# A change to a kernel

A Trainium2 kernel in raw Bass. Each change is traced through the code before it is run; then its result is given, and at the end why.

## The inputs

From the reference program:

~~~python
D_MODEL = 1024
BATCH = 1
SEQ = 256
DEPTH = 1
HEAD_DIM = 64
RWKV_HEADS = 8
RWKV_WIDTH = RWKV_HEADS * HEAD_DIM
MOBA_HEADS = 8
MOBA_WIDTH = MOBA_HEADS * HEAD_DIM
DECAY_LORA = 64
AAA_LORA = 64
GATE_LORA = 160
MOBA_BLOCK = 256
MOBA_TOPK = 3
Q_CHUNK = 64
ROT_DIM = HEAD_DIM // 4
ROPE_THETA = 500000.0
D_FF = 2816
CONV_WIDTH = 3
NORM_EPS = 1e-6
GN_EPS = 64e-5
N_BRANCH = 2
RWKV_IN = 3 * RWKV_WIDTH + DECAY_LORA + AAA_LORA + GATE_LORA
MOBA_IN = 3 * MOBA_WIDTH
GATE_IN = N_BRANCH * D_MODEL
IN_COLS = RWKV_IN + MOBA_IN + GATE_IN
DEPTH_2 = 2
CHUNK = 64
Q_BLOCK = 128
N_MIXERS = 2
N_HEADS = 16
D_ATT = N_HEADS * HEAD_DIM
SSM_GROUP = 16
D_SSM = D_MODEL
N_GROUPS = D_SSM // SSM_GROUP
STATE = 64
_FF_RAW = -(-8 * D_MODEL // 3)
D_FF_2 = -(-_FF_RAW // 256) * 256
N_FOX = (DEPTH_2 + 1) // 2
N_S5 = DEPTH_2 // 2
EPS = 1e-6
DT_MIN = 1e-3
DT_MAX = 1e-1
_drawn_inputs = setup_inputs
def setup_inputs(seed=0):
    out = dict(first_inputs(seed))
    for name, value in second_inputs(seed + 1).items():
        if name != "x":
            out[name + "_2"] = value
    return out
def setup_inputs(seed=0):
    import zlib
    import numpy as np
    out = dict(_drawn_inputs(seed))
    spreads = {}
    factors = {'w_decay_up': 5.408,
     'rwkv_ln_g': 5.681,
     'rwkv_ln_b': 4.033,
     'q_norm_g': 8.0,
     'k_norm_g': 8.0,
     'ffn_conv_b': 3.472,
     'fox_q_gain_2': 4.602,
     'fox_k_gain_2': 4.59,
     's5_lam_re_2': 8.0,
     's5_c_re_2': 2.684,
     's5_c_im_2': 2.681,
     'mix_post_gain_2': 2.981,
     'ffn_pre_gain_2': 2.71,
     'ffn_post_gain_2': 3.9}
    for name, (base, spread) in spreads.items():
        noise = np.random.default_rng([zlib.crc32(name.encode()), seed]).standard_normal(out[name].shape)
        drawn = base * np.exp(spread * noise) if base else spread * noise
        out[name] = jnp.asarray(drawn.astype(out[name].dtype))
    for name, factor in factors.items():
        out[name] = (out[name] * factor).astype(out[name].dtype)
    return out
~~~

## The kernel

This version passes the check below. Parts that the changes do not touch are left out, as marked.

~~~python
from contextlib import ExitStack
import numpy as np
import concourse.bass as bass
from concourse import mybir
ALU = mybir.AluOpType
ACT = mybir.ActivationFunctionType
F32 = mybir.dt.float32
F32R = mybir.dt.float32r
BF16 = mybir.dt.bfloat16
I32 = mybir.dt.int32
AX = mybir.AxisListType.X
P = 128
S = 256
# ... lines 14 to 113 left out
def order_of_work():
# ... lines 115 to 145 left out
    def stream(name, nk, acts, after=None, banks=None):
# ... lines 147 to 150 left out
        def use(n, kp, j, sub, done):
# ... lines 152 to 154 left out
            emit("product", name, n, k, j, banks[j].name, acts.name, acts.k0, first, last, done,
                 both_sides(acts.tok[k])[j], banks[j].free if first else ())
# ... lines 157 to 220 left out
    def to_acts(src, ready, acts, nk, gain=None, k0=0, extra=(), kbs=None):
        for kb in kbs or range(nk // 2):
            b, p, k = bank(), new(), k0 + 2 * kb
            emit("to_acts", p, src, kb, acts.name, acts.k0 + k, gain and (gain[0], gain[1] + k), b.name, b.free,
                 [kb_of(ready[j], kb) for j in range(2)], extra)
            acts.tok[k] = acts.tok[k + 1] = ("lo_of", p, 1)
            if gain is not None:
                acts.tok[k] = ("lo_of", p, 0)
# ... lines 229 to 247 left out
    def flat(ready):
        return tuple(e for part in ready for e in part) if isinstance(ready, list) else (ready,)
# ... lines 250 to 260 left out
    def take(dst, name, j, c0, w, func, b, extra=()):
        assert norm["tok"] is not None
        emit("take", dst, name, j, c0, w, func, b.name, norm["tok"], extra)
# ... lines 264 to 292 left out
    def heads_T(src, dst, nt_, ready, gain=None, extra=(), kbs=None):
# ... lines 294 to 299 left out
        return tuple(toks)
# ... lines 301 to 352 left out
    def take_z(name, dst, w, mu0):
        tiles = [(i, min(P, w - i * P)) for i in range((w + P - 1) // P)]
        done = ()
        for kb in range(0, len(tiles), 2):
# ... lines 357 to 360 left out
            zb_free[ib] = tuple(("z", name, kb, sub) for sub in range(n))
# ... lines 362 to 461 left out
    attention("m", 8, qk_t, tuple(("take", "mv", j) for j in range(2)), fill)
# ... lines 463 to 545 left out
    def residual(stage, names, nk, acts, first, between=None):
# ... lines 547 to 549 left out
        banks = whole(stream(names[0], nk, acts))
# ... lines 551 to 554 left out
        whole(stream(names[1], nk, acts, {(0, TAIL - 1): lambda b_: add(1, 0, b_), (1, 1): lambda b_: first(),
# ... lines 556 to 562 left out
    def conv_tiles(i, n, a_dst, a_name, ca, b_dst, b_name, cb):
        held = {}
        def across(u):
            held[u] = (bank(), bank())
            for part, b, dst, name, c0 in ((0, held[u][0], a_dst, a_name, ca), (1, held[u][1], b_dst, b_name, cb)):
                b.held = True
                emit("conv_T", i, u, part, dst, name, c0, b.name, b.free)
# ... lines 570 to 608 left out
    x2_all = tuple(e for j in range(2) for c in range(2) for e in x2[j][c])
# ... lines 610 to 613 left out
    def postnorm(names, nk, acts, then=None, begun=None, beside_tail=lambda banks: None):
# ... lines 615 to 633 left out
        banks = whole(begun or stream(names[0], nk, acts))
# ... lines 635 to 638 left out
        banks = whole(stream(names[1], nk, acts, {(0, 0): beside_tail, (0, 1): biases, (0, TAIL - 1): half_way, (1, 2): lambda b_: first()}))
        take_in(1, 1, banks)
        close(1)
        gain_free[0] = tuple(("post_times", i, c, j) for c in range(2) for j in range(2))
        norm["h"] = tuple(("post", i, c, j) for c in range(2) for j in range(2))
# ... lines 644 to 671 left out
    def forget_gates():
# ... lines 673 to 678 left out
        emit("forget_mm", b.name, b.free, tuple(e for k in range(8) for e in both_sides(main.tok[k])))
# ... lines 680 to 765 left out
    fox_ready = tuple(qk_t) + (("forget_q",), ("forget_part", 2), ("chead",))
    attention("f", 16, fox_ready, tuple(("take", f"fv{c}", j) for c in range(2) for j in range(2)), step4, q_o)
# ... lines 768 to 772 left out
    x3_all = tuple(e for j in range(2) for c in range(2) for e in x3[j][c])
# ... lines 774 to 848 left out
    def drive(m_):
        bs = [bank() for _ in range(4)]
        emit("drive", m_, [b.name for b in bs], [b.free for b in bs], tuple(u_t[m_]))
# ... lines 852 to 859 left out
    def near(m_, banks):
# ... lines 861 to 889 left out
    emit("s5_scan", 0)
    near(0, si_banks)
    u_t[1].extend(heads_T("h", "uT", 8, us_ready, kbs=[2, 3]))
    emit("s5_add", 2)
    emit("s5_scan", 1)
    drive(1)
    emit("s5_add", 3)
    emit("s5_states", 0)
    emit("s5_scan", 2)
    emit("s5_states", 1)
    emit("s5_scan", 3)
    emit("s5_states", 2)
    emit("s5_states", 3)
    turn(4)
    emit("s5_add", 4)
    emit("s5_far", 0, [b.name for b in y_banks[0]])
    near(1, banks)
    turn(5)
    emit("s5_add", 5)
    turn(6)
    turn(7)
    split_next()
    parts(0)
    parts(1)
    emit("s5_scan", 4)
    emit("s5_add", 6)
    emit("s5_scan", 5)
    emit("s5_add", 7)
    emit("s5_states", 4)
    split_next()
    emit("s5_scan", 6)
    emit("s5_states", 5)
    sg = [stream("sg0", 8, main, banks=si_banks)]
    next(sg[0])
    next(sg[0])
    emit("s5_scan", 7)
    emit("s5_states", 6)
    b2 = [bank() for _ in range(2)]
    for b in b2:
        b.held = True
    sg.append(stream("sg1", 8, main, banks=b2))
    next(sg[1])
    emit("s5_states", 7)
    next(sg[1])
    emit("s5_far", 1, [b.name for b in y_banks[1]])
    parts(2)
    parts(3)
    def sigmoids(c, banks):
        for j in range(2):
            emit("glu_gate", c, j, banks[j].name)
            banks[j].free = (("glu_gate", c, j),)
            banks[j].held = False
    def gated(kb):
        b = bank()
        emit("glu", kb, b.name, b.free)
        b.free = (("glu_y", kb),)
        main.tok[2 * kb] = main.tok[2 * kb + 1] = ("glu_lo", kb)
    sigmoids(0, whole(sg[0]))
    next(sg[1])
    gated(0)
    gated(1)
    sigmoids(1, whole(sg[1]))
    soon.append(lambda: (gated(2), gated(3)))
    x5, second = postnorm(["so0", "so1"], 8, main, ("ffn_pre", 8))
    x6, _ = swiglu(1, second)
    for c in range(2):
        for j in range(2):
            emit("store", c, j, x6[j][c])
    return order
class Tiles:
    pass
def place(nc, ctx):
    t = Tiles()
    def sb(name, shape, dt=F32, stack=ctx):
        return stack.enter_context(nc.sbuf_tensor(name, shape, dt))
    t.st = sb("st", [P, 64])
    t.vec = sb("vec", [P, NVEC])
    with ExitStack() as s0:
        t.raw = [sb(f"raw{i}", [P, 1024], F32, s0) for i in range(NR)]
    t.wlo = [sb(f"wlo{i}", [P, 1024], F32R) for i in range(NR)]
# ... lines 970 to 976 stand in the diff
    t.eps = sb("eps", [P, 4])
    t.nt = sb("nt", [P, 4, 64])
    sb("to_a_multiple_of_512", [P, 16])
    t.bank = {}
    for kind in "wt":
        for i in range(4):
            t.bank[kind, i] = ctx.enter_context(nc.psum_tensor(f"{kind}ps{i}", [P, 512], F32))
    t.acts = {"a": (a_hi, a_lo)}
    with ExitStack() as s1:
        arena = sb("arena", [P, 101 * 256], F32, s1)
        def view(kb, n):
            at0 = int(round(kb * 256))
            return arena[:, at0:at0 + n]
        def halves(kb, n=1024):
            return view(kb, n).rearrange("p (j c) -> p j c", j=2)
        def quarters(kb, n=1024):
            return view(kb, n).rearrange("p (t s) -> p t s", t=4)
        t.yb, t.gates = halves(0), halves(4, 4096)
        t.mq, t.mk, t.mqT, t.mkT, t.mv = halves(4), halves(8), quarters(12), quarters(16), halves(20)
        t.mprob = [view(24, 384), view(25.5, 384)] + [sb(f"mprob{i}", [P, 384], F32, s1)[:, :] for i in (2, 3)]
        t.mprobT = [view(42, 384), sb("mprobT1", [P, 384], F32, s1)[:, :]]
        t.sq = view(30, 512)
        t.rt = view(32, 512).rearrange("p (a n) -> p a n", a=4)
        t.qkg = sb("qkg", [P, 4, 64], F32, s1)
        t.posi = sb("posi", [P, 2], I32, s1)
        t.rope = sb("rope", [P, 6, 2, 8], F32, s1)
        t.mrs = sb("mrs", [P, 32], F32, s1)
        t.mss = t.st[:, 8:40].rearrange("p (i j h) -> p i j h", i=2, j=2)
        t.mrr = t.mrs[:, :].rearrange("p (i j h) -> p i j h", i=2, j=2)
        t.zr, t.zk, t.zv = (quarters(52 + 4 * i) for i in range(3))
        t.lor = view(64, 768).rearrange("p (t s) -> p t s", t=3)
        t.zt = halves(67)
        t.zb = [view(kb, 514).rearrange("p (k s) -> p k s", k=2) for kb in (71, 73.25)]
        t.AR = t.h[:, :, :].rearrange("p j c -> p (j c)").rearrange("p (t c a s) -> p t c a s", t=4, c=2, a=2)
        t.btl, t.ktl = (view(kb, 1024).rearrange("p (t c s) -> p t c s", t=4, c=2) for kb in (28, 32))
        t.Vt = view(36, 1024).rearrange("p (c n) -> p c n", c=2)
        t.Bt, t.Kt = view(40, 512), view(42, 512)
        t.bon, t.gg = quarters(44), quarters(48)
        t.cs = view(76, 1032).rearrange("p (n s) -> p n s", n=8)
        t.Wp = view(80.25, 1032).rearrange("p (n s) -> p n s", n=8)
        t.Wn = view(84.5, 1024).rearrange("p (n s) -> p n s", n=8)
        t.av, t.kk, t.tm = quarters(88.5), quarters(92.5), quarters(96.5)
        t.wlora = view(36, 1024)
        t.wda, t.wgu = t.wlora[:, 0:512], t.wlora[:, 512:1024]
        t.wg2 = view(40, 512)[0:32, :]
        t.r8 = sb("r8", [8, S], F32, s1)
        t.fac = sb("fac", [P, 2, 4], F32, s1)
        t.mmx, t.mnb = sb("mmx", [P, 4, 2], F32, s1), sb("mnb", [P, 4, 2], F32, s1)
        t.msum = sb("msum", [P, 2, 8], F32, s1)
        t.wp1 = t.Wp[:, :, 1:P + 1].rearrange("p (t c) s -> p t c s", t=4)
        t.wp0 = t.Wp[:, :, 0:P].rearrange("p (t c) s -> p t c s", t=4)
        t.wn = t.Wn[:, :, :].rearrange("p (t c) s -> p t c s", t=4)
        t.Sm = view(52, 4096).rearrange("p (h a s) -> p h a s", h=8, a=4)
        t.TT = view(72, 1024).rearrange("p (h s) -> p h s", h=8)
        t.M1 = view(76, 512).rearrange("p (h s) -> p h s", h=8)
        t.Ao = [[view(kb, 512).rearrange("p (h s) -> p h s", h=4) for kb in pair] for pair in ((80, 82), (68, 70))]
        t.RU, t.U = view(84, 512), view(86, 512)
        t.S0 = view(88, 256).rearrange("p (t v) -> p t v", t=4)
# ... lines 1035 to 1041 stand in the diff
        t.aT = [sb(f"aT{i}", [P, 2, S], F32, s3) for i in range(2)]
        t.cv = [sb(f"cv{i}", [P, 2, S], F32, s3) for i in range(2)]
    t.gain = sb("gain0", [P, D])
    t.sqj = sb("sqj", [P, 512])
    with ExitStack() as s4:
        t.fq, t.fk, t.fv, t.fgt = (sb(name, [P, 2, D], F32, s4) for name in ("fq", "fk", "fv", "fgt"))
        t.wf = sb("wf", [P, 8, 16], F32, s4)
        t.wfh, t.wfl = sb("wfh", [P, 8, 8, 16], F32R, s4), sb("wfl", [P, 8, 8, 16], F32R, s4)
        t.fprob = [sb(f"fprob{i}", [P, 384], F32, s4)[:, :] for i in range(4)]
        t.fprobT = [sb(f"fprobT{i}", [P, 384], F32, s4)[:, :] for i in range(2)]
        t.fc = sb("fc", [16, 4, S], F32, s4)
        t.cqt = sb("cqt", [P, 2, 16], F32, s4)
        t.frs = sb("frs", [P, 2, 16], F32, s4)
        t.fmx, t.fnb = sb("fmx", [P, 4, 2], F32, s4), sb("fnb", [P, 4, 2], F32, s4)
        t.fgq = sb("fgq", [P, 1], F32, s4)
        t.cparts = sb("cparts", [P, S], BF16, s4)
        t.chead = sb("chead", [P, 16], BF16, s4)
        t.cone = sb("cone", [P, 16], F32, s4)
        t.fss, t.frr = sb("fss", [P, 64], F32, s4), sb("frr", [P, 64], F32, s4)
        t.fs4 = t.fss[:, :].rearrange("p (i j h) -> p i j h", i=2, j=2)
        t.fr4 = t.frr[:, :].rearrange("p (i j h) -> p i j h", i=2, j=2)
        t.fqT, t.fkT = sb("fqT", [P, 8, S], F32, s4), sb("fkT", [P, 8, S], F32, s4)
    with ExitStack() as s6:
        rot = sb("rot", [P, 4096], F32, s6)
        t.ct, t.stb = (rot[:, 2048 * i:2048 * i + 2048].rearrange("p (i j) -> p i j", i=32) for i in range(2))
        t.tmp512 = [rot[:, 512 * i:512 * i + 512] for i in range(4)]
        t.tmp1024 = [rot[:, 1024 * i:1024 * i + 1024].rearrange("p (k g) -> p k g", k=8) for i in range(4)]
        t.pr = sb("pr", [P, 16, 32], F32, s6)
        t.bt = [sb(f"bt{i}", [P, 8, 2, P], F32, s6) for i in range(4)]
        rdc = sb("rdc", [P, 1024], F32, s6)
        t.rd = [rdc[:, 512 * i:512 * i + 512] for i in range(2)]
        old = CON_AT["bones"]
        t.cc = [sb("cc0", [P, 32, 2, 16], F32, s6)] + [a.rearrange("p (i r c) -> p i r c", i=32, r=2) for a in (t.con[:, old:old + 1024], rdc[:, :])]
        t.bT = [a.rearrange("p (k r c) -> p k r c", k=2, r=2) for a in (t.con[:, old + 1024:old + 1536], t.sqj[:, :])]
        t.eye4 = t.con[:, old + 1536:old + 1568]
        t.skip = t.con[:, old + 1568:old + 1824].rearrange("p (k c) -> p k c", k=8)
        with ExitStack() as s5:
            hidden("f1", s5)
        over = sb("over", [P, 11264], F32, s6)
        t.cp = [over[:, c0:c0 + 3072].rearrange("p (i r k c) -> p i r k c", i=16, r=2, k=3) for c0 in (0, 5632)]
        t.cp3 = over[:, 3072:5120].rearrange("p (i r c) -> p i r c", i=32, r=2)
        t.near = [over[:, c0:c0 + 384].rearrange("p (k d c) -> p k d c", k=4, d=3) for c0 in (5120, 10752)]
        t.uT = over[:, 8704:10752].rearrange("p (k s) -> p k s", k=8)
    with ExitStack() as s5:
        hidden("f2", s5)
    t.sg = [t.h[:, :, 512 * i:512 * (i + 1)] for i in range(2)]
    t.src = {"x": t.x, "h": t.h, "yb": t.yb, "fq": t.fq, "fk": t.fk, "sg0": t.sg[0], "sg1": t.sg[1], "mq": t.mq, "mk": t.mk}
    t.dst = {"mq": t.mq, "mk": t.mk, "mv": t.mv, "zt": t.zt, "gates": t.gates, "at0": t.at[0], "at1": t.at[1], "sg0": t.sg[0], "sg1": t.sg[1],
             "fq": t.fq, "fk": t.fk, "fv": t.fv, "fgt": t.fgt, "h": t.h}
    t.turned = {"mqT": t.mqT, "mkT": t.mkT, "fqT": t.fqT, "fkT": t.fkT, "uT": t.uT}
    t.z = {"lor": t.lor, "zk": t.zk, "zr": t.zr, "zv": t.zv}
    return t
def vcol(t, name, i=0, rows=P):
    return t.vec[0:rows, VEC_AT[name] + i:VEC_AT[name] + i + 1]
def vcols(t, name, n):
    return t.vec[:, VEC_AT[name]:VEC_AT[name] + n]
def const(t, name, n):
    return t.con[:, CON_AT[name]:CON_AT[name] + n]
def heads(ap, n):
    return ap.rearrange("p (h d) -> p h d", h=n)
def wide(ap, n):
    return ap.unsqueeze(2).to_broadcast([ap.shape[0], ap.shape[1], n])
def by2(ap):
    return ap.rearrange("p (k s) -> p k s", k=2)
def by4(ap):
    return ap.rearrange("p (h s) -> p h s", h=4)
def over4(ap):
    return ap.unsqueeze(1).to_broadcast([P, 4, P])
def s5_unit(t, n):
    m_, q = n // 4, n % 4
    flat = t.bt[q][:, :, :, :].rearrange("p k r g -> p (k r g)")[:, 1024 * m_:1024 * m_ + 1024]
    a, b = (flat[:, 512 * i:512 * i + 512].rearrange("p (k r j) -> p k r j", k=4, r=2) for i in range(2))
    tt = slice(16 * m_ + q, 16 * m_ + q + 13, 4)
    cosines, sines = (x[:, tt, :].unsqueeze(2).to_broadcast([P, 4, 2, 64]) for x in (t.ct, t.stb))
    return a, b, flat, cosines, sines, tt
def sync_program(eng, nc, t, s, m, A, out, order):
    sp = Waiter(eng)
    do = {}
    def part(f):
        do[f.__name__] = f
        return f
    def wait_all(events):
        for e in events:
            sp.wait_ge(*m.at(*e))
    def fetch(dst, src, sem, *event):
        nc.sync.dma_start(dst, src).then_inc(m.done(sem, *event, by=16), 16)
    @part
    def ident_load():
        fetch(t.con[:, 0:P], A["ident"], s.ident, "ident")
    @part
    def vec_load():
        fetch(t.vec[:, :], A["vec"], s.con, "con")
    @part
    def x_load(c):
        cols = slice(c * 512, (c + 1) * 512)
        for j in range(2):
            fetch(t.x[:, j, cols], A["x"][j * P:(j + 1) * P, cols], s.x[c, j], "x_in", c, j)
    @part
    def tables():
        fetch(t.con[:, P:NCON], A["con"], s.tab, "con_rest")
        fetch(t.maskw[:, :], A["mask"], s.tab, "tab")
    @part
    def load(n):
        name, kp, w = SLABS[n]
        if n >= NR:
            sp.wait_ge(*m.at("slab", n - NR))
        fetch(t.raw[n % NR][:, 0:2 * w], A["w_" + name][kp], s.raw[n % NR], "raw", n)
    @part
    def moba_loads():
        fetch(t.qkg[:, :, :], A["qkg"], s.att, "gains")
        fetch(t.posi[:, :], A["posi"], s.att, "moba_in")
    @part
    def lora_loads():
        fetch(t.wlora, A["wlora"], s.lora, "wlora")
        fetch(t.wg2, A["wg2"], s.lora, "lora")
    @part
    def load_gain(i, free):
        wait_all(free)
        fetch(t.gain[:, :], A["post"][i:i + 1, :].to_broadcast([P, D]), s.gain, "post_gain", i)
    @part
    def fox_start(x2):
        wait_all(x2)
        fetch(t.wf[:, :, :], A["wf"], s.wf, "wf")
    @part
    def s5_loads(x3):
# ... lines 1167 to 1178 left out
def scalar_program(eng, nc, t, s, m, A, order):
# ... lines 1180 to 1200 left out
    def to_acts(p, src, kb, acts, k, gain, b, freed, ready, extra):
        hi = t.acts[acts][0]
# ... lines 1203 to 1212 left out
    def turn_side(p, j, kb, gname, g0, b, freed, ready):
        hi = t.acts["a"][0]
# ... lines 1215 to 1224 left out
    def take(dst, name, j, c0, w, func, b, r, extra):
# ... lines 1226 to 1229 left out
        activate(t.dst[dst][:, j, c0:c0 + w], t.bank[b][:, 0:w], f, scale=t.st[:, 2 + j:3 + j]).then_inc(m.done(s.act_out, "take", name, j), 1)
# ... lines 1231 to 1363 left out
    def y_scale(kb, b, freed):
        act.wait_ge(*m.at("y", kb))
        act.wait_ge(*m.at("grp", "g3", 1))
        activate(t.acts["a"][0][:, 4 + 2 * kb:6 + 2 * kb, :], t.Y[:, 2 * kb:2 * kb + 2, :], ACT.Copy).then_inc(m.done(s.act_out, "y_hi", kb), 1)
# ... lines 1368 to 1377 left out
    def conv_hi(i, u):
        k = 4 * i + 2 * u
        act.wait_ge(*m.at("conv_gate", i, u))
        activate(t.acts["f0"][0][:, k:k + 2, :], t.cv[u][:, :, :], ACT.Copy).then_inc(m.done(s.act_out, "conv_hi", i, u), 1)
# ... lines 1382 to 1459 left out
    def c_spread(k):
        act.wait_ge(*m.at("c_power", k))
        act.wait_ge(*m.at("slab", SLABS.index(("0dn1", 5, 512))))
        for g in range(2):
            rows, cols = slice(64 * g, 64 * g + 64), slice(16 * g, 16 * g + 16)
            for m_ in range(2):
                activate(t.cp[m_][rows, :, :, k, cols], t.cc[k][rows, 16 * m_:16 * m_ + 16, :, :], ACT.Copy).then_inc(
# ... lines 1467 to 1474 left out
    def k_table(m_, b):
        act.wait_ge(*m.at("k_skip", m_))
        activate(t.near[m_][:, :, 1:3, :], by4(t.bank[b][:, :])[:, :, 32:96].rearrange("p k (d c) -> p k d c", d=2), ACT.Copy).then_inc(
# ... lines 1478 to 1487 left out
    def s5_parts(kb, b):
# ... lines 1489 to 1493 left out
        activate(t.acts["a"][0][:, 2 * kb:2 * kb + 2, :], y2, ACT.Copy).then_inc(m.done(s.act_out, "s5_hi", kb), 1)
# ... lines 1495 to 1499 left out
    def glu(kb, b, freed):
        act.wait_ge(*m.at("glu_y", kb))
        activate(t.acts["a"][0][:, 2 * kb:2 * kb + 2, :], t.uT[:, 2 * kb:2 * kb + 2, :], ACT.Copy).then_inc(m.done(s.act_out, "glu_hi", kb), 1)
# ... lines 1503 to 1505 left out
def vector_program(eng, nc, t, s, m, order):
# ... lines 1507 to 1542 left out
    def to_acts(p, src, kb, acts, k, gain, b, freed, ready, extra):
        hi, lo = t.acts[acts]
# ... lines 1545 to 1554 left out
    def turn_side(p, j, kb, gname, g0, b, freed, ready):
        hi, lo = t.acts["a"]
# ... lines 1557 to 1729 left out
    def pair_scores(c, i, banks, freed):
# ... lines 1731 to 1737 left out
        for u in range(2):
            d = t.Sm[:, 2 * i + u].rearrange("p (w a) s -> p w (a s)", w=2)
            dve.wait_ge(*m.at("pair", c, i, u))
# ... lines 1741 to 1809 left out
    def y_low(kb):
        hi, lo = t.acts["a"]
# ... lines 1812 to 1849 left out
    def conv_lo(i, u):
        hi, lo = t.acts["f0"]
# ... lines 1852 to 1887 left out
    def gate_up(dst, name, up, j, c0, w, b):
# ... lines 1889 to 1891 left out
        V.scalar_tensor_tensor(d, t.bank[b][:, c0:c0 + w], t.st[:, 2 + j:3 + j], d, ALU.mult, ALU.mult).then_inc(
# ... lines 1893 to 2040 left out
    def c_power3():
# ... lines 2042 to 2052 left out
        for g in range(2):
            rows, cols = slice(64 * g, 64 * g + 64), slice(16 * g, 16 * g + 16)
            V.tensor_tensor(t.cp3[rows, :, 0, cols], re[rows], by_im[rows], ALU.add).then_inc(m.done(s.dve_out, "c3_re", g), 1)
            V.tensor_tensor(t.cp3[rows, :, 1, cols], im[rows], by_re[rows], ALU.subtract).then_inc(
# ... lines 2057 to 2076 left out
    def k_table(m_, b):
        dve.wait_ge(*m.at("k_build", 2 * m_ + 1))
        dve.wait_ge(*m.at("skip_weights"))
        V.tensor_tensor(t.near[m_][:, :, 0, :], by4(t.bank[b][:, :])[:, :, 0:32], t.skip[:, 4 * m_:4 * m_ + 4, :], ALU.add).then_inc(
# ... lines 2081 to 2107 left out
    def s5_parts(kb, b):
        hi, lo = t.acts["a"]
# ... lines 2110 to 2113 left out
    def glu(kb, b, freed):
        hi, lo = t.acts["a"]
# ... lines 2116 to 2124 left out
def gpsimd_program(eng, nc, t, s, m, order):
# ... lines 2126 to 2230 left out
    def c_zero():
        pool.wait_ge(*m.at("slab", SLABS.index(("0dn1", 5, 512))))
        for m_ in range(2):
            for g in range(2):
                rows, cols = slice(64 * g, 64 * g + 64), slice(16 - 16 * g, 32 - 16 * g)
                pool.wait_ge(*m.last(s.pool_out))
                G.memset(t.cp[m_][rows, :, :, :, cols].rearrange("p i r k c -> p (i r k) c"), 0.0).then_inc(m.done(s.pool_out, "c_zero", m_, g), 1)
        pool.wait_ge(*m.at("c_zero", 1, 1))
    @part
    def c_power3():
        pool.wait_ge(*m.at("grp", "0dn1", 1))
        for g in range(2):
            rows, cols = slice(64 * g, 64 * g + 64), slice(16 - 16 * g, 32 - 16 * g)
            pool.wait_ge(*m.last(s.pool_out))
            G.memset(t.cp3[rows, :, :, cols], 0.0).then_inc(m.done(s.pool_out, "c3_zero", g), 1)
# ... lines 2246 to 2285 left out
def tensor_program(eng, nc, t, s, m, order):
# ... lines 2287 to 2298 left out
    def product(name, n, k, j, b, acts, k0, first, last, done, ready, freed):
        w, sub = SLABS[n][2], k % 2
        wh, wl = (a[:, sub * w:(sub + 1) * w] for a in (t.whi[n % NH], t.wlo[n % NR]))
        xh, xl = (a[:, k0 + k, j * P:(j + 1) * P] for a in t.acts[acts])
# ... lines 2303 to 2324 left out
    def to_acts(p, src, kb, acts, k, gain, b, freed, ready, extra):
# ... lines 2326 to 2454 left out
    def pair_scores(c, i, banks, freed):
        pe.wait_ge(*m.at("ar", 3))
        pe.wait_ge(*m.at("ktl", 3))
        for n_, keys in enumerate((t.btl, t.ktl)):
            for u in range(2):
# ... lines 2460 to 2463 left out
                if n_:
                    mm.then_inc(m.done(s.pe_side, "pair", c, i, u), 1)
# ... lines 2466 to 2596 left out
    def conv_T(i, u, which, dst, name, c0, b, freed):
        wait_all(freed)
        for sub in range(2):
            for j in range(2):
                k = c0 + (2 * u + sub) * P
# ... lines 2602 to 2605 left out
    def forget_mm(b, freed, ready):
# ... lines 2607 to 2609 left out
        o, (ah, al) = t.bank[b][:, 0:S], t.acts["a"]
# ... lines 2611 to 2650 left out
    def k_build(p, b, freed):
# ... lines 2652 to 2655 left out
        for k in range(2):
            kt = 2 * p + k
            for r in range(2):
                for q in range(4):
                    mm = T.matmul(t.bank[b][32 * q:32 * q + 32, P * (kt % 4):P * (kt % 4) + 96], t.bT[p % 2][:, k, r, 32 * q:32 * q + 32],
                                  t.cp[kt // 4][:, 4 * (kt % 4) + q, r, :, :], start=(r == 0), stop=(r == 1), tile_position=(0, 32 * q))
# ... lines 2662 to 2677 left out
    def y_part(banks, kt, c0, n):
        at0 = 256 * (kt % 2) + c0
        return t.bank[banks[kt % 4 // 2]], slice(at0, at0 + n)
    @part
    def s5_near(m_, banks, freed):
# ... lines 2683 to 2685 left out
        for kt in range(4 * m_, 4 * m_ + 4):
            for lag in range(4):
                w, c0, u0, n = (t.near[m_][:, kt % 4, lag, :], 64 * lag, 0, 192 - 64 * lag) if lag < 3 else (t.skip[:, kt, :], 192, 192, 64)
                b, cols = y_part(banks, kt, c0, n)
# ... lines 2690 to 2693 left out
    def s5_far(m_, banks):
# ... lines 2695 to 2698 left out
        for kt in range(4 * m_, 4 * m_ + 4):
            for step in range(4):
                n = 64 if step == 3 else 63
                b, cols = y_part(banks, kt, 64 * step + 64 - n, n)
                for r in range(2):
                    for q in range(4):
                        c = t.cp3[:, 4 * kt + q, r, :] if step == 2 else t.cp[m_][:, 4 * (kt % 4) + q, r, (1, 2, 0, 0)[step], :]
# ... lines 2706 to 2723 left out
        self.act_hi, self.act_out = make("act_hi"), make("act_out")
# ... lines 2725 to 2785 left out
def arrays_of(inputs):
    I = {k: np.asarray(v) for k, v in inputs.items()}
# ... lines 2788 to 2806 left out
    out["qkg"] = np.stack([rows(I["q_norm_g"]), rows(I["k_norm_g"]), rows(I["q_norm_g"]), rows(I["k_norm_g"])], 1)
# ... lines 2808 to 2813 left out
    out["post"] = np.stack([mp[0], fp[0], mp[1], fp[1]])
# ... lines 2815 to 2873 left out
~~~

## The check

Each version is built for the chip and then run in the instruction-level simulator with its race detector on. The run must end, and the outputs must be finite and agree with the reference within bounds. A version can fail by a data race, a semaphore race, a deadlock, NaN or inf, wrong values, a read of memory that it has not written, or a refusal by the build. The simulator fills memory that was never written with NaN and refuses most reads of bytes that still belong to an earlier tile.

## Change 1, to the kernel above

~~~diff
--- before.py
+++ after.py
@@ -970,7 +970,8 @@
     t.whi = [sb(f"whi{i}", [P, 1024], F32R) for i in range(NH)]
     t.x = sb("x", [P, 2, D])
     t.h = sb("h", [P, 2, D])
-    a_hi, a_lo = sb("a_hi", [P, 8, S], F32R), sb("a_lo", [P, 8, S], F32R)
+    pair = sb("a_pair", [P, 8, S, 2], F32R)
+    a_hi, a_lo = (pair[:, :, :, i] for i in range(2))
     t.con = sb("con", [P, NCON])
     t.maskw = sb("maskw", [P, 3 * P], mybir.dt.int16)
     t.maskb = t.maskw[:, :].bitcast(BF16).rearrange("p (a s) -> p a s", a=3)
@@ -1035,7 +1036,8 @@
         t.Y, t.Y2 = quarters(89), quarters(93)
         t.ua = [view(52 + 2 * i, 512) for i in range(4)]
     def hidden(name, stack):
-        t.acts[name] = (sb(name + "_hi", [P, 22, S], F32R, stack), sb(name + "_lo", [P, 22, S], F32R, stack))
+        pair = sb(name + "_pair", [P, 22, S, 2], F32R, stack)
+        t.acts[name] = tuple(pair[:, :, :, i] for i in range(2))
     with ExitStack() as s3:
         hidden("f0", s3)
         t.at = [sb(f"at{i}", [P, 2, 512], F32, s3) for i in range(2)]
~~~

### Trace

1. Diff, in order.
 - Hunk 1 replaces two tiles `a_hi`, `a_lo` ([P, 8, S] F32R, 8 KiB per partition each) by `a_pair` [P, 8, S, 2]. The names become views with element step 2.
 - Hunk 2 does the same inside `hidden`: `name_hi` and `name_lo` ([P, 22, S]) become one `name_pair` [P, 22, S, 2]. It is called for f0, f1 and f2.
 - No wait, increment, semaphore or bank is edited.

2. Space and shapes. For `a`: 8·256·2·4 = 16384 bytes, as 2·8192 before. For `hidden`: 22·256·2·4 = 45056 bytes, as 2·22528 before. There is no growth. Each view has shape [P, k, S], so `t.acts["a"][0][:, 2 * kb:2 * kb + 2, :]` and `a[:, k0 + k, j * P:(j + 1) * P]` index as before.

3. Are stepped operands legal? `xh` and `xl` become 128 columns at 8-byte step, starting at multiples of 4 bytes. The Trainium skill's SBUF page takes partitions from dim 0 and treats later dims as element steps, with starts aligned to the element size; both hold here. Stepped ScalarE and VectorE outputs in SBUF satisfy the same rule. A VectorE or PE slowdown is only time. No printed line makes this a refusal.

4. Does `a` alias anything? `a_pair` is entered on `ctx`, and no printed line lays another tile over it. Elements 2s and 2s+1 are distinct words, so a hi write never touches a lo word. That hunk closes on layout.

5. Does `hidden` alias anything? In `place`, `with ExitStack() as s5: hidden("f1", s5)` closes, and then `over = sb("over", [P, 11264], F32, s6)` is allocated. 11264·4 = 45056 bytes, exactly f1's size at f1's address. So `t.cp`, `t.cp3`, `t.near` and `t.uT` sit on f1, and the meaning of each offset depends on f1's layout.

6. Old map. hi k is at 256k, lo k at 5632 + 256k.
 - `t.cp` at c0 in (0, 5632), 3072 elements each: cp[0] covers hi k 0..11, cp[1] covers lo k 0..11.
 - `t.cp3` 3072:5120 covers hi k 12..19; `t.uT` 8704:10752 covers lo k 12..19.
 - The second half of 0dn1 reads k = 2·kp + sub, as two k tiles per slab suggest (`sub = k % 2`, loads of `2 * w`). The slab with kp 5 is k 10 and 11. Hence the wait `m.at("slab", SLABS.index(("0dn1", 5, 512)))` covers exactly k 0..11, matching both cp tiles. `c_power3` on the pool instead waits `m.at("grp", "0dn1", 1)`, the whole group, because cp3 covers later k.

7. New map. Pair k is at 512k..512k+511, with hi and lo alternating.
 - cp[0] at 0..3071: k 0..5, all within kp 0..2. Its wait is still enough.
 - cp[1] at 5632..8703: 5632/512 = 11 and 8704/512 = 17, so k 11..16. k 11 belongs to kp 5, but k 12..16 belong to kp 6, 7 and 8.

8. Trips of `c_zero`. Pool waits for slab ("0dn1", 5), then m_ = 0, g = 0 and 1 write cp[0], which is harmless. With m_ = 1, g = 0, it memsets rows 0..63, columns 16..31 of each 32 over 96 (i, r, k) groups from 5632 to 8703. With g = 1 it takes rows 64..127, columns 0..15. Pair 12 is 6144..6655; group 16 starts at 5632 + 16·32 = 6144, so elements 6160..6175 are zeroed in rows 0..63. Those are hi and lo of s = 8..15 of k 12.

9. Does anything order that against the PE reads? `product` reads `xh` and `xl` of k 12 over 128 partitions and columns j·128 onwards, in kp 6, after slab 5 is done. The waits ahead of the memsets in `c_zero` are the slab wait and `m.last(s.pool_out)`, its own engine. Neither waits for kp 6..8, and `product` has no wait on c_zero. The engines are independent and meet only through semaphores, as the Trainium skill's big picture page says. So the memset and the matmul read share bytes without an order.

10. Second writer. `c_spread(k)` on ScalarE waits `c_power` and the same slab 5, then writes `t.cp[m_]` for m_ = 1 in the other 16 columns. This is the same overlap with k 12..16. Where these parts stand in the emitted order is left out, but the printed waits name slab 5 as their release.

11. Remaining aliases, briefly. cp3 at 3072..5119 is pairs 6..9, and its zeroing waits for the whole group. uT at 8704..10751 is pairs 17..20; it is written by `heads_T` for the S5 stage, well after that group. f0 and f2 overlay other stages, and their deciding orders are left out.

12. Weighing. Operands and space hold. The certain fault is cp[1], whose early release was sized for the split layout and now lands on k 12..16 still to be read. Corrupted activations would give wrong values, but the race detector meets the unordered write and read first. Forecast: a data race between the cp[1] writes and the 0dn1 matmul reads.

Verdict before the run: it fails with a data race (chance of passing: 5 in 100).

### Result

The version failed with a data race.

~~~text
RaceCondition: Single-core race (core 0)
WRITE(over) without proper synchronization with prior op READ(f1_pair) which is PE instruction #4101, but this WRITE is only synchronized with PE instructions through #4098.
Prior Instruction I-9841 :  PE Matmult out=[dt.float32@wps0_set:[[512, 128], [1, 512]]] in=[dt.float32r@wlo3_set:[[1024, 128], [1, 512]], dt.float32r@f1_pair_set+6144:[[11264, 128], [2, 128]]] start_tensor_calc=False stop_tensor_calc=False tile_size=(128, 128) tile_position=(0, 0) 
Current Instruction I-2046 : ACT Activation out=[dt.float32@over_set+5632:[[11264, 64], [96, 32], [1, 16]]] in=[dt.float32@cc0_set+512:[[1024, 64], [1, 512]], 0, 1, 0] func=ActivationFunctionType.Copy  update:S[act_out]++1
~~~

## Trying a fix

Steps 7 and 10 found this: ACT `c_spread` writes `over` from 5632, cp[1], while PE #4101 reads `f1_pair` from 6144, pair 12. The ordering reaches only #4098. A repair must put both `cp` tiles on pairs 0..11, which slab 5 releases; later waits on ACT could deadlock.

~~~diff
--- before.py
+++ after.py
@@ -1081,8 +1081,8 @@
             hidden("f1", s5)
         over = sb("over", [P, 11264], F32, s6)
-        t.cp = [over[:, c0:c0 + 3072].rearrange("p (i r k c) -> p i r k c", i=16, r=2, k=3) for c0 in (0, 5632)]
-        t.cp3 = over[:, 3072:5120].rearrange("p (i r c) -> p i r c", i=32, r=2)
-        t.near = [over[:, c0:c0 + 384].rearrange("p (k d c) -> p k d c", k=4, d=3) for c0 in (5120, 10752)]
-        t.uT = over[:, 8704:10752].rearrange("p (k s) -> p k s", k=8)
+        t.cp = [over[:, c0:c0 + 3072].rearrange("p (i r k c) -> p i r k c", i=16, r=2, k=3) for c0 in (0, 3072)]
+        t.cp3 = over[:, 6144:8192].rearrange("p (i r c) -> p i r c", i=32, r=2)
+        t.near = [over[:, c0:c0 + 384].rearrange("p (k d c) -> p k d c", k=4, d=3) for c0 in (10240, 10624)]
+        t.uT = over[:, 8192:10240].rearrange("p (k s) -> p k s", k=8)
     with ExitStack() as s5:
         hidden("f2", s5)
~~~

The two `cp` tiles end at 6144 = 12·512, exactly where slab 5's release ends. `cp3` takes pairs 12..15, `uT` 16..19 and `near` 20..21, none reaching a later k than in the split layout. The views are disjoint and end at 11008 of 11264. The remaining risk is a left-out order over f0 or f2, whose hi and lo also moved; their neighbours seem dead by then, so a pass is likely. Chance of passing: 86 in 100.

The patched version passed the check.

The run confirms the move of `t.cp` to pairs 0..11, with the stepped pairs kept; the patched version was not run on a chip. It cures the fault, adds no wait and gives up no overlap. It moves `t.near[1]` and `t.uT` too. The try's "must" is too strong: waits in `c_spread` and `c_zero` that cover the 0dn1 reads of pairs 12 to 16 would also order these bytes, if they close no cycle of waits; no run tried them. "later waits on ACT could deadlock" and the forecast's f0 and f2 neighbours that "seem dead" are guesses at left-out lines.

## Why change 1 failed

The deciding rule is that a tile laid over an earlier one may be written once waits cover every earlier read and write of the same bytes. The Trainium skill's big picture page says engines synchronise only through semaphores. Before the change `t.cp` lay on hi and lo k 0..11, and the slab 5 wait released exactly those. A chip could multiply by overwritten activations.

The trace in hindsight. The forecast was right. Step 7 decided it, by setting the k tiles under `t.cp[1]` against those the wait covers. Step 10 named the reported writer, `c_spread`, and step 9 the read of k 12. The Pool memset of step 8 is an overlap that the message does not name; the patched version lacks it, since `t.cp` ends at 6143. Step 6 inferred two tiles per slab, and both runs fit that. Step 9's "`product` has no wait on c_zero" rested on left-out lines of `product`; the report shows only that nothing ordered the pair it names. Step 11's "well after that group" for `t.uT` rested on left-out lines too, and step 11 skipped `t.near`.

To carry over. When a buffer's inner layout changes, remap every tile later laid over its bytes by raw offset. Check that each early wait still covers the last old reader of exactly those elements.
